# A change to a kernel

A Trainium2 kernel in raw Bass. Each change is traced through the code before it is run; then its result is given, and at the end why.

## The inputs

From the reference program:

~~~python
D_MODEL = 1024
BATCH = 1
SEQ = 256
DEPTH = 2
CHUNK = 64
N_MIXERS = 2
RMS_EPS = 1e-6
SWA_WINDOW = 128
SWA_CHUNKS = SWA_WINDOW // CHUNK
A_HEADS = 16
A_KV_HEADS = 4
A_GROUP = A_HEADS // A_KV_HEADS
A_HEAD_DIM = 64
A_Q_DIM = A_HEADS * A_HEAD_DIM
A_KV_DIM = A_KV_HEADS * A_HEAD_DIM
A_QKV_DIM = A_Q_DIM + 2 * A_KV_DIM
B_QK_HEADS = 8
B_V_HEADS = 16
B_HEAD_DIM = 128
B_QK_DIM = B_QK_HEADS * B_HEAD_DIM
B_V_DIM = B_V_HEADS * B_HEAD_DIM
B_CONV_DIM = 2 * B_QK_DIM + B_V_DIM
B_IN_DIM = B_CONV_DIM + B_V_DIM + 2 * B_V_HEADS
CONV_WIDTH = 4
D_FF_DENSE = 2816
N_EXPERTS = 8
TOP_K = 2
D_FF_EXPERT = 3584
kernel_name = 'hybrid_swa_sink_gdn_moe_trunk'
_drawn_inputs = setup_inputs
def setup_inputs(seed: int = 0) -> dict:
    key = jax.random.key(seed)
    ks = jax.random.split(key, 24)
    n_a = (DEPTH + 1) // 2
    n_b = DEPTH // 2
    f32 = jnp.float32
    def w(k, shape, fan_in):
        return jax.random.normal(k, shape, f32) * (fan_in ** -0.5)
    dt = jnp.exp(jax.random.uniform(ks[9], (n_b, B_V_HEADS), f32, np.log(1e-3), np.log(1e-1)))
    return {
        'x': jax.random.normal(ks[0], (BATCH, SEQ, D_MODEL), f32),
        'norm_g': 1.0 + 0.02 * jax.random.normal(ks[1], (DEPTH, 2, D_MODEL), f32),
        'final_norm_g': 1.0 + 0.02 * jax.random.normal(ks[2], (D_MODEL,), f32),
        'attn_w_qkv': w(ks[3], (n_a, D_MODEL, A_QKV_DIM), D_MODEL),
        'attn_b_qkv': 0.02 * jax.random.normal(ks[4], (n_a, A_QKV_DIM), f32),
        'attn_sinks': 0.5 * jax.random.normal(ks[5], (n_a, A_HEADS), f32),
        'attn_w_o': w(ks[6], (n_a, A_Q_DIM, D_MODEL), A_Q_DIM),
        'dn_w_in': w(ks[7], (n_b, D_MODEL, B_IN_DIM), D_MODEL),
        'dn_conv_w': w(ks[8], (n_b, CONV_WIDTH, B_CONV_DIM), CONV_WIDTH),
        'dn_a_log': jnp.log(jax.random.uniform(ks[10], (n_b, B_V_HEADS), f32, 1.0, 16.0)),
        'dn_dt_bias': dt + jnp.log(-jnp.expm1(-dt)),
        'dn_norm_g': 1.0 + 0.02 * jax.random.normal(ks[11], (n_b, B_HEAD_DIM), f32),
        'dn_w_o': w(ks[12], (n_b, B_V_DIM, D_MODEL), B_V_DIM),
        'ffn_w_gate': w(ks[13], (n_a, D_MODEL, D_FF_DENSE), D_MODEL),
        'ffn_w_up': w(ks[14], (n_a, D_MODEL, D_FF_DENSE), D_MODEL),
        'ffn_w_down': w(ks[15], (n_a, D_FF_DENSE, D_MODEL), D_FF_DENSE),
        'moe_w_router': w(ks[16], (n_b, D_MODEL, N_EXPERTS), D_MODEL),
        'moe_w_gate': w(ks[17], (n_b, N_EXPERTS, D_MODEL, D_FF_EXPERT), D_MODEL),
        'moe_w_up': w(ks[18], (n_b, N_EXPERTS, D_MODEL, D_FF_EXPERT), D_MODEL),
        'moe_w_down': w(ks[19], (n_b, N_EXPERTS, D_FF_EXPERT, D_MODEL), D_FF_EXPERT),
    }
def setup_inputs(seed=0):
    import zlib
    import numpy as np
    out = dict(_drawn_inputs(seed))
    spreads = {}
    factors = {}
    for name, (base, spread) in spreads.items():
        noise = np.random.default_rng([zlib.crc32(name.encode()), seed]).standard_normal(out[name].shape)
        drawn = base * np.exp(spread * noise) if base else spread * noise
        out[name] = jnp.asarray(drawn.astype(out[name].dtype))
    for name, factor in factors.items():
        out[name] = (out[name] * factor).astype(out[name].dtype)
    return out
~~~

## The kernel

This version passes the check below. Parts that the changes do not touch are left out, as marked.

~~~python
from contextlib import ExitStack
import numpy as np
import concourse.bass as bass
from concourse import mybir
ALU = mybir.AluOpType
ACT = mybir.ActivationFunctionType
F32 = mybir.dt.float32
F32R = mybir.dt.float32r
I32 = mybir.dt.int32
U32 = mybir.dt.uint32
AX_X = mybir.AxisListType.X
P = 128
SEQ = 256
TB = SEQ // P
# ... lines 15 to 19 left out
HEADS, KV_HEADS, HD = 16, 4, 64
QKV = (HEADS + 2 * KV_HEADS) * HD
# ... lines 22 to 24 left out
LEVELS = 7
VH = 16
GROUPS = 4
GH = VH // GROUPS
# ... lines 29 to 36 left out
TABLE = {}
def table():
    i, j = np.arange(P)[:, None], np.arange(P)[None, :]
    parts = {
        "ident": i == j,
        "tri": i <= j,
# ... lines 43 to 51 stand in the diff
        at += P
        out.append(a.astype(np.float32))
    return np.ascontiguousarray(np.concatenate(out, axis=1))
def alibi():
    slope = np.exp2(-8.0 * np.arange(1, HEADS + 1, dtype=np.float32) / HEADS)
    dist = np.abs(np.arange(CHUNK)[:, None] + CHUNK - np.arange(2 * CHUNK)[None, :]).astype(np.float32)
    a = -(slope.reshape(PAIRS, 2, 1, 1) * dist).transpose(1, 2, 0, 3).reshape(P, PAIRS, 2 * CHUNK)
    first = a.copy()
    first[:, :, :CHUNK] = -BIG
    return np.ascontiguousarray(np.stack([first, a]).astype(np.float32).reshape(2, P, PAIRS * P))
def trunk(nc, x, norm_g, final_norm_g, w_qkv, b_qkv, sinks, w_o, w_in, conv_w, a_log, dt_bias, dn_norm_g,
# ... lines 63 to 65 left out
    bank = [b[:, :] for b in psum]
    base = (nc.sbuf_base + 63) // 64 * 64
    KB = 1024
    def at(name, n, kb, dt=F32, parts=P):
        return nc.alloc_sbuf_tensor_at(name, [parts, n], dt, offset=base + int(kb * KB))
    raw = at("raw", RAW * PANEL, 0)
    whi = at("whi", SPLIT * PANEL, 48, F32R)
    wlo = at("wlo", SPLIT * PANEL, 72, F32R)
# ... lines 74 to 80 stand in the diff
    squares = at("squares", TB * D, W0 + 4)[:, :].rearrange("p (b d) -> p b d", b=TB)
    qkv = at("qkv", TB * QKV, W0 + 12)[:, :].rearrange("p (b d) -> p b d", b=TB)
    qT = at("qT", HEADS * SEQ, W0 + 24)[0:HD, :].rearrange("p (n h q) -> p n h q", n=NCH, h=HEADS)
    kT = at("kT", KV_HEADS * (CHUNK + SEQ), W0 + 40)[0:HD, :].rearrange("p (h t) -> p h t", h=KV_HEADS)
    abias = at("abias", 2 * PAIRS * P, W0 + 45)[:, :].rearrange("p (n f) -> p n f", n=2)
    bqkv = at("bqkv", QKV, W0 + 53)
    sc = [at(f"sc{n}", PAIRS * P, W0 + kb) for n, kb in enumerate((59, 63, 4, 8))]
    att = at("att", 5 * NCH * 8, W0 + 0)
    pT = at("pT", PAIRS * P, W0 + 67)[:, :].rearrange("p (j c) -> p j c", j=PAIRS)
    vsh = at("vsh", 2 * 256, W0 + 71)[:, :].rearrange("p (n f) -> p n f", n=2)
    hhi = at("hhi", 512, W0 + 16, F32R)
    hlo = at("hlo", 512, W0 + 18, F32R)
    sil = at("sil", 512, W0 + 30)
# ... lines 94 to 100 stand in the diff
    prj_v = at("prj_v", TB * 512, W0 + 4)[:, :].rearrange("p (b d) -> p b d", b=TB)
    attnT, wT = eight("attnT", 28), eight("wT", 32)
    cvall = at("cvall", 8 * SEQ, W0 + 36)[:, :].rearrange("p (n f) -> p n f", n=8)
# ... lines 104 to 114 stand in the diff
    h2hi = at("h2hi", TB * D, W0 + 0, F32R)[:, :].rearrange("p (b d) -> p b d", b=TB)
    h2lo = at("h2lo", TB * D, W0 + 8, F32R)[:, :].rearrange("p (b d) -> p b d", b=TB)
    sel = at("sel", TB * P, W0 + 20, F32R)[:, :].rearrange("p (b s) -> p b s", b=TB)
    selT = at("selT", TB * P, W0 + 21, F32R)
    picked = at("picked", D, W0 + 16)
    yhi = at("yhi", D, W0 + 22, F32R)
    ylo = at("ylo", D, W0 + 26, F32R)
    esil = at("esil", 1024, W0 + 54)
    ehid = at("ehid", 1024, W0 + 58)
    ehhi = at("ehhi", 1024, W0 + 62, F32R)
    ehlo = at("ehlo", 1024, W0 + 66, F32R)
    hTf = at("hTf", KT * SEQ, W0 + 34)[:, :].rearrange("p (k t) -> p k t", k=KT)
    gain3 = at("gain3", D, W0 + 42)
    H3 = at("H3", TB * D, W0 + 46)[:, :].rearrange("p (b d) -> p b d", b=TB)
# ... lines 129 to 154 left out
    wba = at("wba", KT * 2 * VH, W0 + 72.0 - 1)
    npass = at("npass", 1, 131.8125, I32)
    ngain = at("ngain", BH, W0 + 72)
    cwrow = at("cwrow", P, 131.875)
    grow = at("grow", P, 132.875, parts=4 * KT)
    def tb_(name):
        return tabs[:, TABLE[name]:TABLE[name] + P]
    ident = tb_("ident")
    with ExitStack() as ctx:
        def sem(name):
            if name not in sems:
                sems[name] = ctx.enter_context(nc.semaphore(name))
            return sems[name]
# ... lines 168 to 233 left out
                    self.one(self.n, self.n)
                    self.n += 1
        def last_turn(engine):
            again = engine.value_load(npass[0:1, 0:1], min_val=0, max_val=1)
            return again * NE + (NE - 1)
        FILLED = ((2, 3, 4, 5, 6, 7, 7, 8, 9, 10, 11, 12, 12, 12), (2, 3, 4, 5, 6, 8, 9, 10, 11, 12, 13, 14, 15, 16),
# ... lines 240 to 245 stand in the diff
            tile = (2 * g + t) if t < 2 else (8 + 2 * g + t - 2) if t < 4 else (16 + 4 * g + t - 4)
            return convw_v[:, w, tile:tile + 1]
        def group_part(g):
            return oall[g % 2]
        def head_src(f):
            b_ = bank[f % 4][0:HD, :]
# ... lines 252 to 258 left out
        def _(sp):
            x_rows = x[0].rearrange("(b p) d -> p b d", p=P)
            sp.dma_start(ident, tab[:, 0:P]).then_inc(ident_loaded, 16)
# ... lines 262 to 265 left out
            def panel(n, src, free):
                if free is not None:
# ... lines 268 to 279 left out
            sp.dma_start(tabs[:, P:], tab[:, P:]).then_inc(tab_loaded, 16)
# ... lines 281 to 304 left out
            def body(e, it, following):
                def panel_of(i, src):
                    expert_panel(B_MOE + i, it * EP + (B_MOE + i - RAW + 1), src)
                def gate_up(c, e_, at_):
                    n = 2 if c == ECH - 1 else 4
                    for k, w in enumerate((e_gate, e_up)):
                        for i in range(n):
                            panel_of(at_ + k * n + i, in_rows(w, e_, c, i))
                def down(c, at_):
                    for i in range(2 if c == ECH - 1 else 4):
                        r = c * 1024 + i * 256
                        panel_of(at_ + i, down_rows[bass.ds(e * FFE + r, 256), :].unsqueeze(0))
# ... lines 317 to 322 left out
                if following is not None:
# ... lines 324 to 340 left out
        def _(pool):
# ... lines 342 to 350 left out
            def spread_g(g):
                for b in range(TB):
                    f_ = g32[:, b * VH + g * GH:b * VH + g * GH + GH].unsqueeze(2).broadcast_to([P, GH, P])
                    c_ = tb_("tri").unsqueeze(1).broadcast_to([P, GH, P])
                    i = pool.tensor_tensor(gm[:, 4 * b:4 * b + 4, :], c_, f_, ALU.mult)
                i.then_inc(sem("gm_ready"), 1)
            rsqrt(rs, ms, 2, "ms_ready", 1, 1.0 / D)
            for n in range(NCH - 1):
                s3 = sc[n][:, :].rearrange("p (j k) -> p j k", j=PAIRS)
                pool.wait_ge(sem("sums_ready"), n + 1)
                pool.tensor_tensor(s3, s3, rsum[n].unsqueeze(2).broadcast_to([P, PAIRS, P]), ALU.mult)\
# ... lines 362 to 366 left out
            spread_g(0)
            def scaled(g, src0, dst, fac):
                for b in range(TB):
                    s_ = qk[:, 4 * b + src0:4 * b + src0 + 2, :].unsqueeze(2).broadcast_to([P, 2, 2, P])
                    f_ = fac[:, b * VH + g * GH:b * VH + g * GH + GH].rearrange("p (k r) -> p k r", r=2)
                    f_ = f_.unsqueeze(3).broadcast_to([P, 2, 2, P])
# ... lines 373 to 384 stand in the diff
                for b in range(TB):
                    be = beta[:, b * VH + g * GH:b * VH + g * GH + GH].unsqueeze(2).broadcast_to([P, GH, P])
                    i = pool.tensor_tensor(EB[:, 4 * b:4 * b + 4, :], E[:, 4 * b:4 * b + 4, :], be, ALU.mult)
                i.then_inc(sem("EB_ready"), 1)
                pool.wait_ge(sem("qkn_ready"), g + 1)
                scaled(g, 0, qdec, egc)
# ... lines 391 to 402 stand in the diff
                    i = pool.tensor_tensor(z_, z_, ngain[:, :].unsqueeze(1).broadcast_to([P, GH, BH]), ALU.mult)
                i.then_inc(sem("zg_ready"), 1)
                if g + 1 < GROUPS:
                    pool.wait_ge(sem("dTT_psum"), 2 * (LEVELS - 1) * (g + 1))
                    spread_g(g + 1)
                for b in range(TB):
# ... lines 409 to 412 left out
        def _(act):
# ... lines 414 to 418 left out
            def hi(n, v):
# ... lines 420 to 422 left out
                act.copy(slot(whi, n, SPLIT), slot(raw, n, RAW)).then_inc(hi_ready, 1)
# ... lines 424 to 445 left out
            act.copy(vsh[HD:P, 0, :], qkv[0:HD, 0, QKV - 256:])
            act.copy(vsh[0:HD, 1, :], qkv[HD:P, 0, QKV - 256:])
            act.copy(vsh[HD:P, 1, :], qkv[0:HD, 1, QKV - 256:]).then_inc(sem("vsh_ready"), 1)
            hi_panels.upto(4)
            def heads_sb(f0, f1, step):
                for f in range(f0, f1, step):
                    act.wait_ge(sem("head_psum"), f + 1)
                    act.copy(head_dst(f), head_src(f)).then_inc(sem("head_sb"), 1)
# ... lines 454 to 466 left out
            def probs_T(n):
# ... lines 468 to 470 left out
                for h in range(2):
                    i = act.copy(pT[:, 4 * h:4 * h + 4, :], bank[h].rearrange("p (j c) -> p j c", j=4))
                i.then_inc(sem("pT_ready"), 1)
            def attended_hi(n):
                act.wait_ge(sem("oT_psum"), n + 1)
                o_ = bank[2 + n % 2].rearrange("p (j t) -> p j t", j=PAIRS)
                act.copy(xhi[:, :].rearrange("p (j t) -> p j t", j=PAIRS)[:, :, n * CHUNK:(n + 1) * CHUNK], o_)\
# ... lines 478 to 493 left out
            for c in range(FCH + 1):
                if c < FCH:
# ... lines 496 to 503 left out
                    act.copy(hhi[:, :], bank[2]).then_inc(sem("hhi_ready"), 1)
# ... lines 505 to 507 left out
            act.copy(hhi[:, 0:256], wba[:, :]).then_inc(sem("wba_hi"), 1)
# ... lines 509 to 511 left out
            act.copy(hid[0:2 * VH, 0:SEQ], bank[4][0:2 * VH, 0:SEQ]).then_inc(sem("baT_ready"), 1)
# ... lines 513 to 522 left out
            def gate_sums():
                act.wait_ge(sem("gsum_psum"), 1)
                act.activation(egc, bank[5][:, 0:32], ACT.Exp)
                act.copy(gc, bank[5][:, 0:32]).then_inc(sem("gate_act"), 1)
                act.wait_ge(sem("gate_dve"), 3)
                act.activation(etail, etail, ACT.Exp).then_inc(sem("gate_act"), 1)
            def four(n):
                return bank[n].rearrange("p (n f) -> p n f", n=4)
# ... lines 531 to 535 left out
            def outputs_hi(g):
                for f in range(2):
                    act.wait_ge(sem("on_psum"), 2 * g + f + 1)
                    act.copy(onhi[:, f * 512:(f + 1) * 512], bank[f]).then_inc(sem("onhi_ready"), 1)
# ... lines 540 to 546 left out
            for g in range(GROUPS):
# ... lines 548 to 564 left out
                for b in range(TB):
                    i = act.activation(qkT[:, 4 * b:4 * b + 4, :], four(4 + b), ACT.Square)
                i.then_inc(sem("qk_squares"), 1)
                for b in range(TB):
                    i = act.copy(qk[:, 4 * b:4 * b + 4, :], four(4 + b))
# ... lines 570 to 578 left out
                for b in range(TB):
                    i = act.copy(qkT[:, 4 * b:4 * b + 4, :], four(b))
                i.then_inc(sem("qkT_ready"), 1)
                act.wait_ge(sem("qdT_psum"), g + 1)
                for b in range(TB):
                    i = act.copy(qdecT[:, 4 * b:4 * b + 4, :], four(4 + b))
                i.then_inc(sem("qdT_ready"), 1)
# ... lines 586 to 599 stand in the diff
                act.wait_ge(sem("wT_psum"), g + 1)
                for b in range(TB):
                    i = act.copy(wT[:, 4 * b:4 * b + 4, :], four(4 + b))
                i.then_inc(sem("wT_ready"), 1)
                for b in range(TB):
                    act.wait_ge(sem("v_psum"), g * TB + b + 1)
                    act.copy(vnew, bank[2].rearrange("p (h d) -> p h d", h=GH)).then_inc(sem("v_ready"), 1)
                    act.wait_ge(sem("o_psum"), g * TB + b + 1)
                    for h in range(GH):
# ... lines 609 to 615 left out
            for j in range(4):
                act.wait_ge(sem("hT_psum"), 13 + j)
                act.copy(hTf[:, 2 * j:2 * j + 2, :], bank[j].rearrange("p (k t) -> p k t", k=2)).then_inc(sem("hTf_ready"), 1)
            for b in range(TB):
                act.wait_ge(sem("h2_ready"), b + 1)
                act.copy(h2hi[:, b, :], H3[:, b, :]).then_inc(sem("h2hi_ready"), 1)
            def ehi(n, done):
                act.wait_ge(landed[n % RAW], done * (16 * EP // RAW) + 16 * (n // RAW + 1))
                act.wait_ge(panel_used, done * EP + (n - SPLIT + 1))
                act.copy(slot(whi, n, SPLIT), slot(raw, n, RAW)).then_inc(hi_ready, 1)
# ... lines 626 to 630 left out
            def hidden_hi(u, wide_):
                act.wait_ge(sem("ehT_psum"), u + 1)
                for h in range(2 if wide_ else 1):
                    i = act.copy(ehhi[:, h * 512:(h + 1) * 512], bank[6 + h])
                i.then_inc(sem("ehhi_ready"), 1)
            def picked_rows(done):
                for h in range(2):
                    act.wait_ge(sem("pick_psum"), done + (h + 1))
                    act.copy(picked[:, h * 512:(h + 1) * 512], bank[6 + h]).then_inc(sem("picked_ready"), 1)
            def gathered_hi(done):
                for h in range(2):
                    act.wait_ge(sem("gath_psum"), done + (h + 1))
                    act.copy(xhi[:, h * 512:(h + 1) * 512], bank[6 + h]).then_inc(sem("gxhi_ready"), 1)
            def output_hi(used):
                act.wait_ge(panel_used, used)
                for h in range(2):
                    i = act.copy(yhi[:, h * 512:(h + 1) * 512], bank[4 + h])
                i.then_inc(sem("yhi_ready"), 1)
            def body(it, last):
# ... lines 650 to 662 left out
                act.copy(selT[:, :], bank[6][:, 0:256]).then_inc(sem("selT_ready"), 1)
# ... lines 664 to 702 left out
        def _(dve):
# ... lines 704 to 708 left out
            def lo(n, v):
                dve.wait_ge(hi_ready, v + 1)
                dve.tensor_tensor(slot(wlo, n, SPLIT), slot(raw, n, RAW), slot(whi, n, SPLIT).bitcast(F32),
                                  ALU.subtract).then_inc(lo_ready, 1)
# ... lines 713 to 724 left out
            def split_lo(norm):
                for j in range(4):
                    dve.wait_ge(sem("xhi_ready"), 4 * norm + j + 1)
                    for k in range(2 * j, 2 * j + 2):
                        s_ = slice(k * SEQ, (k + 1) * SEQ)
                        i = dve.scalar_tensor_tensor(out=xlo[:, s_], in0=bank[j][:, k % 2 * SEQ:(k % 2 + 1) * SEQ],
                                                     scalar=gcol[:, norm * KT + k:norm * KT + k + 1],
                                                     in1=xhi[:, s_].bitcast(F32), op0=ALU.mult, op1=ALU.subtract)
# ... lines 733 to 768 left out
            def largest(n):
# ... lines 770 to 779 left out
                dve.tensor_tensor(es[n], sink8, mx[n], ALU.subtract).then_inc(sem("max_ready"), 1)
# ... lines 781 to 814 left out
            for c in range(FCH + 1):
                if c < FCH:
# ... lines 817 to 819 left out
                    for b in range(TB):
                        s_ = slice(b * 256, b * 256 + 256)
# ... lines 822 to 826 left out
                    dve.tensor_tensor(hlo[:, :], bank[2], hhi[:, :].bitcast(F32), ALU.subtract)\
# ... lines 828 to 832 left out
            dve.tensor_tensor(hlo[:, 0:256], wba[:, :], hhi[:, 0:256].bitcast(F32), ALU.subtract).then_inc(sem("wba_lo"), 1)
# ... lines 834 to 842 left out
            two = lambda t: t.rearrange("p (b h) -> p b h", b=TB)
            twice = lambda t: t.unsqueeze(1).broadcast_to([P, TB, VH])
            dve.tensor_scalar(beta, beta, 1.0, None, ALU.add)
            link(dve.tensor_tensor(two(sa), a2, twice(dtb), ALU.add))
# ... lines 847 to 851 left out
            dve.scalar_tensor_tensor(out=two(g32), in0=two(sb_), scalar=-1.0, in1=twice(alog),
# ... lines 853 to 856 left out
            dve.tensor_tensor(etail, bank[5][:, 32:64], gc, ALU.subtract).then_inc(sem("gate_dve"), 1)
# ... lines 858 to 862 left out
            dve.tensor_tensor(w3, w3, gcol[:, 3 * KT:4 * KT].unsqueeze(2).broadcast_to([P, KT, NE]), ALU.mult)
# ... lines 864 to 870 left out
            def outputs_lo(g):
                for f in range(2):
                    dve.wait_ge(sem("onhi_ready"), 2 * g + f + 1)
                    s_ = slice(f * 512, (f + 1) * 512)
                    dve.tensor_tensor(onlo[:, s_], bank[f], onhi[:, s_].bitcast(F32), ALU.subtract).then_inc(sem("onlo_ready"), 1)
# ... lines 876 to 894 left out
            for g in range(GROUPS):
# ... lines 896 to 904 left out
                dve.tensor_reduce(ss8, qkT, AX_X, ALU.add).then_inc(sem("qk_sums"), 1)
                dve.wait_ge(sem("R_psum"), g + 1)
                for b in range(TB):
                    col = gc[:, b * VH + g * GH:b * VH + g * GH + GH].unsqueeze(2).broadcast_to([P, GH, P])
                    i = dve.tensor_tensor(E[:, 4 * b:4 * b + 4, :], bank[b].rearrange("p (n f) -> p n f", n=4), col, ALU.subtract)
# ... lines 910 to 916 left out
                dve.tensor_tensor(qk, qk, r8.unsqueeze(2).broadcast_to([P, 8, P]), ALU.mult).then_inc(sem("qkn_ready"), 1)
                dve.wait_ge(sem("back_psum"), 2 * g + 2)
                for b in range(TB):
                    be = beta[:, b * VH + g * GH:b * VH + g * GH + GH].unsqueeze(2).broadcast_to([P, GH, P])
# ... lines 921 to 928 left out
                def shared(b, m):
                    kk = bank[2 + b].rearrange("p (k m f) -> p k m f", k=2, m=2)[:, :, m, :]
                    return kk.unsqueeze(2).broadcast_to([P, 2, 2, P])
                def by_pairs(t, b):
                    return t[:, 4 * b:4 * b + 4, :].rearrange("p (k r) f -> p k r f", r=2)
                for b in range(TB):
                    i = dve.tensor_tensor(by_pairs(A, b), shared(b, 1), by_pairs(EB, b), ALU.mult)
                i.then_inc(sem("A_ready"), 1)
                dve.wait_ge(sem("A_ready"), g + 1)
                level0 = tb_("level0").unsqueeze(1).broadcast_to([P, GH, P])
                eye = ident.unsqueeze(1).broadcast_to([P, GH, P])
                for b in range(TB):
                    dve.tensor_tensor(T[:, 4 * b:4 * b + 4, :], A[:, 4 * b:4 * b + 4, :], level0, ALU.mult)\
                        .then_inc(sem("T0_ready"), 1)
                dve.wait_ge(sem("masked"), g + 1)
                for b in range(TB):
                    i = dve.tensor_tensor(by_pairs(attnT, b), shared(b, 0), by_pairs(E, b), ALU.mult)
                i.then_inc(sem("attn_ready"), 1)
                dve.wait_ge(sem("attn_ready"), g + 1)
                for b in range(TB):
# ... lines 949 to 967 stand in the diff
                for b in range(TB):
                    if b == 0:
                        dve.wait_ge(sem("s_psum"), g + 1)
                        dve.tensor_copy(S, bank[3].rearrange("p (h d) -> p h d", h=GH)).then_inc(sem("S_ready"), 1)
                    elif g + 1 < GROUPS:
                        z_scaled(g + 1)
                    dve.wait_ge(sem("rs_ready"), 3 + 3 * g + 2 + b)
                    o3 = otmp[b][:, :].rearrange("p (h d) -> p h d", h=GH)
                    link(dve.tensor_tensor(o3, bank[b].rearrange("p (h d) -> p h d", h=GH),
                                           r8[:, 4 * b:4 * b + 4].unsqueeze(2).broadcast_to([P, GH, BH]), ALU.mult))
# ... lines 978 to 999 left out
            for b in range(TB):
                dve.wait_ge(sem("h2hi_ready"), b + 1)
                i = dve.tensor_tensor(h2lo[:, b, :], H3[:, b, :], h2hi[:, b, :].bitcast(F32), ALU.subtract)
            i.then_inc(sem("h2lo_ready"), 1)
            def elo(n, done):
                dve.wait_ge(hi_ready, done * EP + (n + 1))
                dve.tensor_tensor(slot(wlo, n, SPLIT), slot(raw, n, RAW), slot(whi, n, SPLIT).bitcast(F32),
                                  ALU.subtract).then_inc(lo_ready, 1)
            def hidden(u, used, wide_):
                dve.wait_ge(sem("esil_ready"), u + 1)
                dve.wait_ge(panel_used, used)
                for h in range(2 if wide_ else 1):
                    s_ = slice(h * 512, (h + 1) * 512)
                    i = dve.tensor_tensor(ehid[:, s_], bank[2 + h], esil[:, s_], ALU.mult)
                i.then_inc(sem("ehid_ready"), 1)
            def hidden_lo(u, wide_):
                dve.wait_ge(sem("ehhi_ready"), u + 1)
                for h in range(2 if wide_ else 1):
                    s_ = slice(h * 512, (h + 1) * 512)
                    i = dve.tensor_tensor(ehlo[:, s_], bank[6 + h], ehhi[:, s_].bitcast(F32), ALU.subtract)
                i.then_inc(sem("ehlo_ready"), 1)
            def select(turn):
                for b in range(TB):
                    i = dve.tensor_scalar(sel[:, b, :], tb_("iota"), pos[:, b, bass.ds(turn, 1)], None, ALU.is_equal)
                i.then_inc(sem("sel_ready"), 1)
            def gathered_lo(done):
                for h in range(2):
                    dve.wait_ge(sem("gxhi_ready"), done + (h + 1))
                    s_ = slice(h * 512, (h + 1) * 512)
                    dve.tensor_tensor(xlo[:, s_], bank[6 + h], xhi[:, s_].bitcast(F32), ALU.subtract)\
                        .then_inc(sem("gxlo_ready"), 1)
            def output_lo(it):
                dve.wait_ge(sem("yhi_ready"), it + 1)
                for h in range(2):
                    s_ = slice(h * 512, (h + 1) * 512)
                    i = dve.tensor_tensor(ylo[:, s_], bank[4 + h], yhi[:, s_].bitcast(F32), ALU.subtract)
# ... lines 1036 to 1098 left out
            for b in range(TB):
                dve.tensor_scalar(oh1[:, b * NE:(b + 1) * NE], tb_("iota")[:, 0:NE], i3[:, b, 0:1], None, ALU.is_equal)
# ... lines 1101 to 1151 left out
        def _(pe):
# ... lines 1153 to 1222 left out
            pe.transpose(bank[4][:, 4 * KT:4 * KT + P], cwrow[:, :], ident).then_inc(sem("rows_psum"), 1)
# ... lines 1224 to 1245 left out
            def scores(n_, j0, j1):
                if n_ >= 2:
                    pe.wait_ge(sem("score_sb"), n_ - 1)
# ... lines 1249 to 1259 left out
            def attend(c):
# ... lines 1261 to 1264 left out
                for kv in range(KV_HEADS):
                    v_ = qkv[:, c // 2, QKV - 256 + kv * HD:QKV - 256 + (kv + 1) * HD] if c % 2 else \
# ... lines 1267 to 1338 left out
            def project(g, i):
# ... lines 1340 to 1350 left out
                if m < 2:
                    for k in range(KT):
                        if g == 0 and i == 0 and k % 2 == 0:
                            pe.wait_ge(sem("xlo_ready"), 8 + k // 2 + 1)
                        i_ = triple(bank[6 + b][:, m * 256:(m + 1) * 256], *xT(k, b), nn, slice(k * 256, (k + 1) * 256),
                                    k == 0, k == KT - 1)
                else:
                    for k in range(4):
                        kt = m % 2 * 4 + k
                        i_ = triple(bank[6 + b], *xT(kt, b), nn, slice(k * 512, (k + 1) * 512), kt == 0, kt == KT - 1)
                if b == 1:
                    i_.then_inc(panel_used, 1)
            def output(g, i, o_):
# ... lines 1364 to 1367 left out
                for k in range(4):
                    s_ = slice(k * SEQ + b * P, k * SEQ + (b + 1) * P)
                    i_ = triple(o_, onhi[:, s_], onlo[:, s_], nn, slice(k * 512, (k + 1) * 512), k == 0, k == 3)
# ... lines 1371 to 1385 left out
            def outputs_T(g):
                pe.wait_ge(sem("o_done"), TB * (g + 1))
                for f in range(2):
                    for kk in range(2):
                        for b in range(TB):
                            i = pe.transpose(bank[f][:, kk * SEQ + b * P:kk * SEQ + (b + 1) * P],
                                             group_part(g)[:, b, (2 * f + kk) * P:(2 * f + kk + 1) * P], ident)
# ... lines 1393 to 1404 left out
            for g in range(GROUPS):
# ... lines 1406 to 1417 left out
                for half in range(2):
                    pe.wait_ge(sem(("prj_qk_ready", "prj_v_ready")[half]), g + 1)
                    for t in range(4 * half, 4 * half + 4):
                        src = (group_part(g), prj_v)[half]
                        for b in range(TB):
                            i = pe.transpose(conv_src(t)[:, b * P:(b + 1) * P], src[:, b, t % 4 * P:(t % 4 + 1) * P], ident)
# ... lines 1424 to 1434 left out
                for t in range(4):
                    for b in range(TB):
                        i = pe.transpose(bank[4 + b][:, t * P:(t + 1) * P], cvall[:, t, b * P:(b + 1) * P], ident)
# ... lines 1438 to 1442 left out
                for b in range(TB):
                    i = pe.matmul(bank[b], tb_("ones"), gm[:, 4 * b:4 * b + 4, :], start=True, stop=True)
                i.then_inc(sem("R_psum"), 1)
                pe.wait_ge(sem("convs_ready"), 2 * g + 2)
                for t in range(4):
                    for b in range(TB):
                        i = pe.transpose(bank[2 + b][:, t * P:(t + 1) * P], cvall[:, 4 + t, b * P:(b + 1) * P], ident)
# ... lines 1450 to 1453 left out
                for b in range(TB):
                    for t in range(4):
                        i = pe.transpose(bank[b][:, t * P:(t + 1) * P], qk[:, 4 * b + t, :], ident)
# ... lines 1457 to 1460 left out
                for b in range(TB):
                    for kh in range(2):
                        kq = qkT[:, 4 * b:4 * b + 4, :].rearrange("p (m k) f -> p k m f", m=2)[:, kh]
                        i = pe.matmul(bank[2 + b][:, kh * 256:(kh + 1) * 256], qkT[:, 4 * b + 2 + kh, :], kq,
# ... lines 1465 to 1467 left out
                for m in range(8):
                    i = pe.transpose(bank[4 + m // 4][:, m % 4 * P:(m % 4 + 1) * P], qdec[:, m, :], ident)
                i.then_inc(sem("qdT_psum"), 1)
                filling(5)
                for b in range(TB):
                    pe.wait_ge(sem("T0_ready"), 2 * g + b + 1)
                    for h in range(GH):
                        i = pe.transpose(bank[b][:, h * P:(h + 1) * P], T[:, 4 * b + h, :], ident)
                    i.then_inc(sem("TT0_psum"), 1)
                filling(6)
                pe.wait_ge(sem("qdT_ready"), g + 1)
# ... lines 1479 to 1513 stand in the diff
                    i = pe.matmul(bank[4 + m // 4][:, m % 4 * P:(m % 4 + 1) * P], kbe[:, m, :], TT[:, m, :], start=True, stop=True)
                i.then_inc(sem("wT_psum"), 1)
                filling(13)
                for b in range(TB):
                    pe.wait_ge(*((sem("S_ready"), g + 1) if b else (sem("wT_ready"), g + 1)))
                    for h in range(GH):
                        o_ = bank[2][:, h * P:(h + 1) * P]
                        m = 4 * b + h
                        i = pe.matmul(o_, TT[:, m, :], vb[:, m, :], start=True, stop=b == 0)
# ... lines 1523 to 1526 left out
                    if b == 0:
                        for h in range(GH):
                            i = pe.matmul(bank[3][:, h * P:(h + 1) * P], ktail[:, h, :], vnew[:, h, :], start=True, stop=True)
                        i.then_inc(sem("s_psum"), 1)
                    for h in range(GH):
# ... lines 1532 to 1555 left out
            pe.matmul(bank[0][:, 0:3 * NE], tb_("tri"), own, start=True, stop=False)
            pe.matmul(bank[0][:, 0:3 * NE], tb_("ones"), earlier, start=False, stop=True).then_inc(sem("rank_psum"), 1)
# ... lines 1558 to 1561 left out
            def gate_up(n0, done, first, end):
                for j in range(first, end):
# ... lines 1564 to 1566 left out
                    for k in range(2):
                        kt = 2 * i + k
                        for h in range(2):
                            at_ = k * 1024 + h * 512
                            last = triple(bank[2 * m + h], *gxT(kt), n, slice(at_, at_ + 512), kt == 0, kt == KT - 1)
                    last.then_inc(panel_used, 1)
            def gate_up_half(n0, done, first, end):
                for j in range(first, end):
# ... lines 1575 to 1577 left out
                    for k in range(4):
                        kt = 4 * i + k
                        last = triple(bank[2 * m], *gxT(kt), n, slice(k * 512, (k + 1) * 512), kt == 0, kt == KT - 1)
                    last.then_inc(panel_used, 1)
            def down(n0, done, u, m0, m1, first, last):
                pe.wait_ge(sem("ehlo_ready"), u + 1)
                for m in range(m0, m1):
                    n = n0 + m
                    pe.wait_ge(lo_ready, done * EP + (n + 1))
                    for k in range(2):
                        s_ = slice((2 * m + k) * P, (2 * m + k + 1) * P)
                        for h in range(2):
                            i = triple(bank[4 + h], ehhi[:, s_], ehlo[:, s_], n, slice(k * 1024 + h * 512, k * 1024 + (h + 1) * 512),
                                       first and m == 0 and k == 0, last and m == m1 - 1 and k == 1)
                    i.then_inc(panel_used, 1)
            def hidden_T(u, wide_):
                pe.wait_ge(sem("ehid_ready"), u + 1)
                for k in range(8 if wide_ else 4):
                    i = pe.transpose(bank[6 + k // 4][:, k % 4 * P:(k % 4 + 1) * P], ehid[:, k * P:(k + 1) * P], ident)
                i.then_inc(sem("ehT_psum"), 1)
            def pick(tokens):
                pe.wait_ge(sem("sel_ready"), tokens + 1)
                for h in range(2):
                    s_ = slice(h * 512, (h + 1) * 512)
# ... lines 1602 to 1605 left out
            def gather(done):
                for h in range(2):
                    pe.wait_ge(sem("picked_ready"), done + (h + 1))
                    for k in range(4):
                        d_ = slice((4 * h + k) * P, (4 * h + k + 1) * P)
                        i = pe.transpose(bank[6 + h][:, k * P:(k + 1) * P], picked[:, d_], ident)
                    i.then_inc(sem("gath_psum"), 1)
            def scatter(k):
                b, h = divmod(k, 2)
                s_, t_ = slice(h * 512, (h + 1) * 512), selT[:, b * P:(b + 1) * P]
                pe.matmul(bank[6 + k % 2], t_, yhi[:, s_], start=True, stop=False)
                pe.matmul(bank[6 + k % 2], t_, ylo[:, s_], start=False, stop=True).then_inc(sem("comb_psum"), 1)
            def body(it, last):
# ... lines 1619 to 1631 left out
                for b in range(TB):
                    i = pe.transpose(bank[6][:, b * P:(b + 1) * P], sel[:, b, :].bitcast(F32), ident)
# ... lines 1634 to 1695 left out
~~~

## The check

Each version is built for the chip and then run in the instruction-level simulator with its race detector on. The run must end, and the outputs must be finite and agree with the reference within bounds. A version can fail by a data race, a semaphore race, a deadlock, NaN or inf, wrong values, a read of memory that it has not written, or a refusal by the build. The simulator fills memory that was never written with NaN and refuses most reads of bytes that still belong to an earlier tile.

## Change 1, to the kernel above

~~~diff
--- before.py
+++ after.py
@@ -43,9 +43,9 @@
         "ones": (i >= 0) & (j >= 0),
         "iota": j + 0 * i,
     }
-    for n in range(LEVELS):
-        s = 1 << n
-        parts[f"level{n}"] = (i // (2 * s) == j // (2 * s)) & (i // s % 2 == 1) & (j // s % 2 == 0)
+    parts["level0"] = (i // 2 == j // 2) & (i % 2 == 1) & (j % 2 == 0)
+    for n in range(1, LEVELS - 1):
+        parts[f"level{n}"] = (i % 64 >> n) == (j % 64 >> n)
     at, out = 0, []
     for name, a in parts.items():
         TABLE[name] = at
@@ -74,7 +74,7 @@
     xhi = at("xhi", 2048, 96, F32R)
     xlo = at("xlo", 2048, 104, F32R)
     X = at("X", TB * D, 112)[:, :].rearrange("p (b d) -> p b d", b=TB)
-    tabs = at("tabs", 11 * P, 120)
+    tabs = at("tabs", 10 * P, 120)
     par = at("par", 964, 128)
     S = at("S", GH * BH, 131.875)[:, :].rearrange("p (h d) -> p h d", h=GH)
     W0 = 133.875
@@ -94,7 +94,7 @@
     hid = at("hid", 512, W0 + 32)
     def eight(name, kb):
         return at(name, 8 * P, W0 + kb)[:, :].rearrange("p (n f) -> p n f", n=8)
-    kbe, qdec, off0 = eight("kbe", 0), eight("qdec", 4), eight("off0", 8)
+    kbe, qdec = eight("kbe", 0), eight("qdec", 4)
     oall = [at(f"oall{n}", TB * 512, W0 + 12 + 4 * n)[:, :].rearrange("p (b d) -> p b d", b=TB) for n in range(2)]
     onhi = at("onhi", 4 * SEQ, W0 + 20, F32R)
     onlo = at("onlo", 4 * SEQ, W0 + 24, F32R)
@@ -104,11 +104,13 @@
     qdecT, ktail = eight("qdecT", 36), eight("ktail", 40)
     qk = eight("qk", 44)
     vb = eight("vb", 48)
-    qkT, off1 = eight("qkT", 52), eight("off1", 52)
+    qkT = eight("qkT", 52)
     A = eight("A", 56)
     EB, T = eight("EB", 60), eight("T", 60)
     E, TT = eight("E", 64), eight("TT", 64)
-    gm, Pm = eight("gm", 68), eight("Pm", 68)
+    gm = eight("gm", 68)
+    Tc = at("Tc", GH * P, W0 + 8)[:, :].rearrange("p (h f) -> p h f", h=GH)
+    Pc = at("Pc", GH * 64, W0 + 68)[:, :].rearrange("p (h f) -> p h f", h=GH)
     vnew = at("vnew", GH * BH, W0 + 0)[:, :].rearrange("p (h d) -> p h d", h=GH)
     osq = at("osq", 512, W0 + 8)
     otmp = [at(f"otmp{b}", 512, W0 + kb) for b, kb in enumerate((10, 2))]
@@ -240,6 +242,8 @@
                   (2, 3, 4, 5, 6, 8, 9, 10, 11, 12, 13, 14, 15, 16), (0, 0, 1, 2, 3, 4, 4, 4, 4, 4, 4, 4, 4, 4))
         AHEAD = ((4, 5, 6, 6, 7, 7, 8, 8, 9, 9), (4, 5, 6, 7, 8, 8, 9, 9, 10, 11), (4, 5, 6, 7, 8, 8, 9, 9, 10, 11),
                  (3, 3, 4, 4, 4, 4, 4, 4, 4, 4))
+        def of_blocks(t, lv, odd):
+            return t.rearrange("p (g two c) -> p g two c", two=2, c=1 << lv)[:, :, odd, :]
         def conv_src(t):
             return bank[(4, 5, 2, 3)[t // 2]][:, t % 2 * SEQ:(t % 2 + 1) * SEQ]
         def tap(g, t, w):
@@ -373,12 +377,6 @@
                     d_ = dst[:, 4 * b:4 * b + 4, :].rearrange("p (k r) f -> p k r f", r=2)
                     i = pool.tensor_tensor(d_, s_, f_, ALU.mult)
                 i.then_inc(sem("scaled"), 1)
-            def off_diagonal(g, lv):
-                o = off0 if lv % 2 else off1
-                if lv >= 3:
-                    pool.wait_ge(sem("P_psum"), (g * (LEVELS - 1) + lv - 2) * 2)
-                m_ = tb_(f"level{lv}").unsqueeze(1).broadcast_to([P, 8, P])
-                pool.tensor_tensor(o, A, m_, ALU.mult).then_inc(sem("off_ready"), 1)
             for g in range(GROUPS):
                 rsqrt(r8, ss8, 8, "qk_sums", g + 1, 1.0)
                 pool.wait_ge(sem("decay_ready"), g + 1)
@@ -391,12 +389,8 @@
                 pool.wait_ge(sem("EB_ready"), g + 1)
                 pool.tensor_tensor(E, E, tb_("tri").unsqueeze(1).broadcast_to([P, 8, P]), ALU.mult).then_inc(sem("masked"), 1)
                 pool.wait_ge(sem("A_ready"), g + 1)
-                off_diagonal(g, 1)
-                off_diagonal(g, 2)
                 scaled(g, 2, kbe, ebeta)
                 scaled(g, 2, ktail, etail)
-                for lv in range(3, LEVELS):
-                    off_diagonal(g, lv)
                 pool.wait_ge(sem("z_ready"), g + 1)
                 for b in range(TB):
                     z_ = group_part(g)[:, b, :].rearrange("p (h d) -> p h d", h=GH)
@@ -586,14 +580,10 @@
                 ahead(2)
                 for lv in range(1, LEVELS):
                     u = g * (LEVELS - 1) + lv - 1
-                    for b in range(TB):
-                        act.wait_ge(sem("P_psum"), 2 * u + b + 1)
-                        act.copy(Pm[:, 4 * b:4 * b + 4, :], four(2 + b)).then_inc(sem("P_ready"), 1)
-                    if lv < LEVELS - 1:
-                        v_ = g * (LEVELS - 2) + lv - 1
-                        for b in range(TB):
-                            act.wait_ge(sem("T_psum"), 2 * v_ + b + 1)
-                            act.copy(T[:, 4 * b:4 * b + 4, :], four(b)).then_inc(sem("T_ready"), 1)
+                    for q in range(2):
+                        act.wait_ge(sem("T_psum"), 2 * u + q + 1)
+                        act.copy(Tc[:, 2 * q:2 * q + 2, :], bank[q][:, 0:256].rearrange("p (h f) -> p h f", h=2))\
+                            .then_inc(sem("T_ready"), 1)
                     if more and lv == 1:
                         projected(g + 1, 1)
                     ahead(2 + lv)
@@ -949,19 +939,27 @@
                     dve.wait_ge(sem("TT0_psum"), 2 * g + b + 1)
                     dve.tensor_tensor(TT[:, 4 * b:4 * b + 4, :], eye, bank[b].rearrange("p (n f) -> p n f", n=4), ALU.subtract)\
                         .then_inc(sem("TT0_ready"), 1)
-                for b in range(TB):
-                    t_ = T[:, 4 * b:4 * b + 4, :]
-                    dve.tensor_tensor(t_, eye, t_, ALU.subtract).then_inc(sem("T1_ready"), 1)
                 ahead(2)
                 for lv in range(1, LEVELS):
                     u = g * (LEVELS - 1) + lv - 1
-                    for b in range(TB):
-                        dve.wait_ge(sem("dTT_psum"), 2 * u + b + 1)
-                        t_ = TT[:, 4 * b:4 * b + 4, :]
-                        if lv == 1:
-                            dve.wait_ge(sem("TT0_ready"), 2 * g + b + 1)
-                        dve.tensor_tensor(t_, t_, bank[4 + b].rearrange("p (n f) -> p n f", n=4), ALU.subtract)\
-                            .then_inc(sem("TT_ready"), 1)
+                    for q in range(2):
+                        dve.wait_ge(sem("P_psum"), 2 * u + q + 1)
+                        p_ = bank[2 + q][:, 0:128].rearrange("p (h f) -> p h f", h=2)
+                        if lv < LEVELS - 1:
+                            same = tb_(f"level{lv}")[:, 0:64].unsqueeze(1).broadcast_to([P, 2, 64])
+                            i = dve.tensor_tensor(Pc[:, 2 * q:2 * q + 2, :], p_, same, ALU.mult)
+                        else:
+                            i = dve.tensor_copy(Pc[:, 2 * q:2 * q + 2, :], p_)
+                        i.then_inc(sem("P_ready"), 1)
+                    if lv == 1:
+                        dve.wait_ge(sem("TT0_ready"), 2 * g + 2)
+                    for q in range(2):
+                        dve.wait_ge(sem("dTT_psum"), 2 * u + q + 1)
+                        for b in range(TB):
+                            for h in (2 * q, 2 * q + 1):
+                                d_ = bank[2 + 2 * b + q][:, (h % 2) * 64:(h % 2 + 1) * 64].rearrange("p (g c) -> p g c", c=1 << lv)
+                                t_ = of_blocks(TT[:, 4 * b + h, :], lv, 1)
+                                dve.tensor_tensor(t_, t_, d_, ALU.subtract).then_inc(sem("TT_ready"), 1)
                     if g and lv == 3:
                         add_outputs(g - 1, 1, lambda b, h: 6 + b).then_inc(sem("outputs_added"), 1)
                     ahead(2 + lv)
@@ -1479,35 +1477,33 @@
                 pe.wait_ge(sem("attn_ready"), g + 1)
                 for lv in range(1, LEVELS):
                     u = g * (LEVELS - 1) + lv - 1
-                    o = off0 if lv % 2 else off1
-                    pe.wait_ge(sem("off_ready"), u + 1)
-                    for b in range(TB):
+                    for q in range(2):
                         if lv == 1:
-                            pe.wait_ge(sem("TT0_ready"), 2 * g + b + 1)
+                            pe.wait_ge(sem("TT0_ready"), 2 * g + 2)
                         else:
-                            pe.wait_ge(sem("TT_ready"), 2 * (u - 1) + b + 1)
-                        for h in range(GH):
-                            i = pe.matmul(bank[2 + b][:, h * P:(h + 1) * P], o[:, 4 * b + h, :], TT[:, 4 * b + h, :],
-                                          start=True, stop=True)
+                            pe.wait_ge(sem("TT_ready"), 8 * (u - 1) + 4 * q + 4)
+                        for h in (2 * q, 2 * q + 1):
+                            for b in range(TB):
+                                i = pe.matmul(bank[2 + q][64 * b:64 * b + 64, h % 2 * 64:(h % 2 + 1) * 64],
+                                              of_blocks(A[:, 4 * b + h, :], lv, 0), of_blocks(TT[:, 4 * b + h, :], lv, 1),
+                                              start=True, stop=True)
                         i.then_inc(sem("P_psum"), 1)
+                        for h in (2 * q, 2 * q + 1):
+                            for b in range(TB):
+                                i = pe.transpose(bank[q][64 * b:64 * b + 64, h % 2 * P:(h % 2 + 1) * P],
+                                                 of_blocks(TT[:, 4 * b + h, :], lv, 0), ident)
+                        i.then_inc(sem("T_psum"), 1)
                     filling(6 + lv)
-                    for b in range(TB):
-                        pe.wait_ge(sem("P_ready"), 2 * u + b + 1)
-                        if lv > 1:
-                            pe.wait_ge(sem("T_ready"), 2 * (g * (LEVELS - 2) + lv - 2) + b + 1)
-                        else:
-                            pe.wait_ge(sem("T1_ready"), 2 * g + b + 1)
-                        for h in range(GH):
-                            i = pe.matmul(bank[4 + b][:, h * P:(h + 1) * P], T[:, 4 * b + h, :], Pm[:, 4 * b + h, :],
-                                          start=True, stop=True)
+                    for q in range(2):
+                        pe.wait_ge(sem("P_ready"), 2 * u + q + 1)
+                        pe.wait_ge(sem("T_ready"), 2 * u + q + 1)
+                        for h in (2 * q, 2 * q + 1):
+                            for b in range(TB):
+                                k_ = slice(64 * b, 64 * b + 64)
+                                i = pe.matmul(bank[2 + 2 * b + q][:, h % 2 * 64:(h % 2 + 1) * 64], Tc[k_, h, :], Pc[k_, h, :],
+                                              start=True, stop=True)
                         i.then_inc(sem("dTT_psum"), 1)
-                    if lv < LEVELS - 1:
-                        for b in range(TB):
-                            pe.wait_ge(sem("TT_ready"), 2 * u + b + 1)
-                            for h in range(GH):
-                                i = pe.transpose(bank[b][:, h * P:(h + 1) * P], TT[:, 4 * b + h, :], ident)
-                            i.then_inc(sem("T_psum"), 1)
-                pe.wait_ge(sem("TT_ready"), 2 * (LEVELS - 1) * (g + 1))
+                pe.wait_ge(sem("TT_ready"), 8 * (LEVELS - 1) * (g + 1))
                 pe.wait_ge(sem("scaled"), 3 * g + 3)
                 pe.wait_ge(sem("vb_ready"), g + 1)
                 for m in range(8):
~~~

### Trace

1. The hunks, in order.
- Table: `level0` is kept. `level1`..`level5` become same-block masks modulo 64, and `level6` goes.
- `tabs` shrinks from 11 to 10 blocks of P.
- `off0`, `off1` and `Pm` go. `Tc` (W0+8, 2 KiB) and `Pc` (W0+68, 1 KiB) appear.
- `of_blocks` is added: every second block of 1<<lv columns.
- Pool: `off_diagonal`, its `P_psum` waits and `off_ready` go.
- Act: copies banks 0 and 1 into `Tc` on `T_psum`, incrementing `T_ready`, at all six levels.
- DVE: `T1_ready` goes. DVE masks banks 2 and 3 into `Pc`, then subtracts banks 2..5 from odd columns of TT, with 8 `TT_ready` per level.
- PE: compact P, compact transpose, K=64 products.

2. Table size. The names are ident, tri, ones, iota, level0 and level1..level5, which is 10, equal to `10 * P`. `level6` would be asked for only at lv=6, and there the code takes the `else` branch, `tensor_copy`. `i % 64 >> n` parses as (i%64)>>n. This closes for the printed users; the declaration of `tab` is left out.

3. Algebra. The old code formed P = A_off^T TT and then TT -= T^T P. New P is `of_blocks(A,lv,0)`^T times `of_blocks(TT,lv,1)`, giving 64 x 64. Could unmasked A contribute wrong terms? At lv=1, TT is block diagonal in blocks of 2, with exact zeros elsewhere (eye minus a transpose of A*level0). Compact column c therefore sums only k in its own odd block, so P[x,c] is exact when x and c share a pair, and a stray otherwise. The compact index is pair*2+offset, so `(i%64>>1)==(j%64>>1)` keeps exactly the same pair. Middle, lv=3: blocks of 8, compact >>3, the same rule. Last, lv=6: one pair, x in 0..63, c from 64..127, and TT there has rows 64..127 only, so no mask is needed. Closed.

4. Could unmasked A carry inf? The old `tensor_tensor(o, A, m_, ALU.mult)` over whole A would turn inf into NaN through a zero mask, and those NaNs entered a matmul. The old kernel passed, so A is finite over its whole extent. Zeros of TT times finite A stay zero.

5. Second product. `Tc[k,r]` = TT[r, even column k] from the transpose. `matmul(Tc[k_,h,:], Pc[k_,h,:])` sums over k to give [128,64], which is T^T P on odd columns. For odd-block rows r, TT[r, even columns] is zero while the matrix is still block diagonal, so nothing is disturbed. `d_` is 64 columns as (g c), and `t_` is 128/(2c) groups of c: 32x2 at lv=1, 8x8 at lv=3, 1x64 at lv=6. Shapes agree.

6. Layout. P for head h, block b lies in bank 2+q, partitions 64b.., columns h%2*64. DVE reads `[:, 0:128]` as (2,64) into `Pc[:, 2q:2q+2]`. The transpose lies in bank q, columns h%2*128, and Act reads 0:256 as (2,128). All partitions of a q's two heads are written before that q's K=64 reads, so no unwritten byte is met.

7. Operand legality. Outputs start at partition 0 or 64 with M=64, and K=64 operands both start at 64b; the Trainium skill's tensor-engine page ties the tile position to those starts at 0/32/64/96. Stationary operands are now [128,G,c] with dim 0 still the partition. The transpose input has 64 elements per partition against 64 output partitions. Does the builder accept a multi-dim stationary operand? The Trainium skill's SBUF page measured TensorE's stationary operand with later steps, so hardware takes it. A builder assertion cannot be excluded from the printed lines.

8. Row tiles. The Trainium skill's PSUM page warns that two row tiles may not write one bank at once. For q=0, b=0 goes to bank 2 and b=1 to bank 4; for q=1, banks 3 and 5, from `bank[2 + 2 * b + q]`. P and the transposes use all rows and differ in column tile only. Each P or dTT is a single start/stop matmul, so clearing bits of the bank harms no open sum.

9. Semaphore counts. With g=0, lv=1, u=0: P_psum and T_psum reach 1 then 2, and DVE waits 1, 2, as does Act. P_ready and T_ready likewise, then dTT_psum 1, 2. TT_ready rises by 4 per q, 8 per level. At lv=2, u=1, PE waits 4 (q=0) and 8 (q=1), which matches. At g=1, lv=4: u=9, PE waits 68 and 72, and nine finished levels give 72. End of g=3: 8*6*4=192, matching the final wait. Pool's `dTT_psum` wait 12(g+1) still equals 2 per level times 6.

10. PSUM reuse. Banks 0 and 1 at lv=1 held T0 transposes; `TT0_ready` 2g+2 says both were read. Later, the previous level's T_ready 1 and 2 were both waited on before dTT. Bank 2+q gets dTT only after P_ready of that q, and the next P only after TT_ready 8(u-1)+4q+4, which includes the b=0 and b=1 subtracts. At lv=1, banks 2 and 3 held the kk products, released by `attn_ready`, and banks 4 and 5 held qdec transposes, released by `qdT_ready`. Fillings write 6+b. No bank is shared across engines at one time.

11. SBUF reuse. PE now reads A directly; DVE itself waited `A_ready` before issuing the instruction that raises `attn_ready`, so PE's wait covers A. The next A write follows DVE's last dTT_psum wait, hence all P reads. Pc rewrites follow dTT_psum of both q at the previous level. Tc rewrites follow T_psum of this level, and PE matmuls complete in program order, so the previous reads are over.

12. Pc against gm, both at W0+68: DVE writes Pc after R_psum (gm read), and Pool's next gm follows the twelfth dTT_psum of the group. Closed by `pool.wait_ge(sem("dTT_psum"), ...)`.

13. Tc at W0+8..10 against osq at the same bytes: osq's users stand in left-out lines. In the printed structure the squares come after `wT_psum`, by which time Tc's last PE read is done; prj_v ends at W0+8 and otmp[0] begins at W0+10. The old off0 overlapped osq and otmp[0] as well and was written by Pool earlier in the group.

14. Same-engine hazard on TT: the DVE in-place subtract at lv reads its own lv-1 writes. dTT_psum for q implies PE waited TT_ready for that q. At lv=1, `dve.wait_ge(sem("TT0_ready"), 2 * g + 2)` covers it. PE's reads of odd and even columns for both q come before dTT q=0 in the queue.

15. Removed waits. T is no longer rewritten, and its only reader is the T0 transpose, finished before dTT; Pool's EB of the next group comes after the spread wait. `kbe` and `ktail` previously followed only the unguarded levels 1 and 2, so they lose nothing. The z scaling still waits `z_ready`. Act's `ahead(2 + lv)` can now run before dTT, but the guards in its body are left out. `projected(g+1,1)` fills prj_v over qdec, whose PE reads preceded the `qdT_psum` that Act waited on.

16. Cycle check. PE issues P and T for both q, needing only the previous level's TT_ready; DVE waits both P_psum before either dTT, which PE can supply. Filling stays between P and dTT, and `ahead(1+lv)` still precedes it on DVE and Act. No cycle appears.

17. Weighing: algebra, counts, banks and overlays close. The riskiest new access is PE writing dTT into bank 2+q over P, closed by `pe.wait_ge(sem("P_ready"), 2 * u + q + 1)`. What is left is builder acceptance of the strided stationary and transpose operands, and the hidden users. The forecast is a pass.

Verdict before the run: it passes the check (chance of passing: 84 in 100).

### Result

The version was refused by the build.

~~~text
AssertionError: matmul: the stationary operand (lhsT) lowers to [[1024, 128], [4, 32], [1, 2]], which must be a [K, M] pattern with exactly one free dimension (got 3 dims including the partition dim); slice or rearrange lhsT so its free dims merge (the compiler back end: "RHS AP can only have one free dimension")
  line 1689, in kernel: trunk(nc, *args)
  line 1149, in trunk: @block.tensor
  line 1487, in _: i = pe.matmul(bank[2 + q][64 * b:64 * b + 64, h % 2 * 64:(h % 2 + 1) * 64],
~~~

## Trying a fix

Step 7 named this risk and left it open. The refusal is of `of_blocks(A[:, 4 * b + h, :], lv, 0)` at lv=1: [1024, 128] is the partition dim, and [4, 32], [1, 2] are 32 blocks of 2 columns. The compact transpose, `in.T @ identity`, gives its data the same form. Both need packed columns; Pool can pack A, DVE TT.

~~~diff
--- before.py
+++ after.py
@@ -112,4 +112,6 @@
     Tc = at("Tc", GH * P, W0 + 8)[:, :].rearrange("p (h f) -> p h f", h=GH)
     Pc = at("Pc", GH * 64, W0 + 68)[:, :].rearrange("p (h f) -> p h f", h=GH)
+    Te = at("Te", 8 * 64, W0 + 70)[:, :].rearrange("p (n f) -> p n f", n=8)
+    Ac = [at(f"Ac{n}", 8 * 64, W0 + 52 + 2 * n)[:, :].rearrange("p (n f) -> p n f", n=8) for n in range(2)]
     vnew = at("vnew", GH * BH, W0 + 0)[:, :].rearrange("p (h d) -> p h d", h=GH)
     osq = at("osq", 512, W0 + 8)
@@ -245,4 +247,7 @@
         def of_blocks(t, lv, odd):
             return t.rearrange("p (g two c) -> p g two c", two=2, c=1 << lv)[:, :, odd, :]
+        def pack_even(engine, dst, src, lv):
+            s_ = src.rearrange("p n (g two c) -> p n g two c", two=2, c=1 << lv)[:, :, :, 0, :]
+            return engine.tensor_copy(dst.rearrange("p n (g c) -> p n g c", c=1 << lv), s_)
         def conv_src(t):
             return bank[(4, 5, 2, 3)[t // 2]][:, t % 2 * SEQ:(t % 2 + 1) * SEQ]
@@ -378,4 +383,8 @@
                     i = pool.tensor_tensor(d_, s_, f_, ALU.mult)
                 i.then_inc(sem("scaled"), 1)
+            def off_diagonal(g, lv):
+                if lv >= 3:
+                    pool.wait_ge(sem("P_psum"), (g * (LEVELS - 1) + lv - 2) * 2)
+                pack_even(pool, Ac[lv % 2], A, lv).then_inc(sem("off_ready"), 1)
             for g in range(GROUPS):
                 rsqrt(r8, ss8, 8, "qk_sums", g + 1, 1.0)
@@ -390,6 +399,10 @@
                 pool.tensor_tensor(E, E, tb_("tri").unsqueeze(1).broadcast_to([P, 8, P]), ALU.mult).then_inc(sem("masked"), 1)
                 pool.wait_ge(sem("A_ready"), g + 1)
+                off_diagonal(g, 1)
+                off_diagonal(g, 2)
                 scaled(g, 2, kbe, ebeta)
                 scaled(g, 2, ktail, etail)
+                for lv in range(3, LEVELS):
+                    off_diagonal(g, lv)
                 pool.wait_ge(sem("z_ready"), g + 1)
                 for b in range(TB):
@@ -940,4 +953,12 @@
                     dve.tensor_tensor(TT[:, 4 * b:4 * b + 4, :], eye, bank[b].rearrange("p (n f) -> p n f", n=4), ALU.subtract)\
                         .then_inc(sem("TT0_ready"), 1)
+                def pack_TT(q, lv):
+                    for b in range(TB):
+                        m_ = slice(4 * b + 2 * q, 4 * b + 2 * q + 2)
+                        i = pack_even(dve, Te[:, m_, :], TT[:, m_, :], lv)
+                    i.then_inc(sem("Te_ready"), 1)
+                dve.wait_ge(sem("TT0_ready"), 2 * g + 2)
+                for q in range(2):
+                    pack_TT(q, 1)
                 ahead(2)
                 for lv in range(1, LEVELS):
@@ -961,4 +982,7 @@
                                 t_ = of_blocks(TT[:, 4 * b + h, :], lv, 1)
                                 dve.tensor_tensor(t_, t_, d_, ALU.subtract).then_inc(sem("TT_ready"), 1)
+                        if lv < LEVELS - 1:
+                            dve.wait_ge(sem("TT_ready"), 8 * u + 4 * q + 4)
+                            pack_TT(q, lv + 1)
                     if g and lv == 3:
                         add_outputs(g - 1, 1, lambda b, h: 6 + b).then_inc(sem("outputs_added"), 1)
@@ -1483,8 +1507,10 @@
                         else:
                             pe.wait_ge(sem("TT_ready"), 8 * (u - 1) + 4 * q + 4)
+                        pe.wait_ge(sem("off_ready"), u + 1)
+                        pe.wait_ge(sem("Te_ready"), 2 * u + q + 1)
                         for h in (2 * q, 2 * q + 1):
                             for b in range(TB):
                                 i = pe.matmul(bank[2 + q][64 * b:64 * b + 64, h % 2 * 64:(h % 2 + 1) * 64],
-                                              of_blocks(A[:, 4 * b + h, :], lv, 0), of_blocks(TT[:, 4 * b + h, :], lv, 1),
+                                              Ac[lv % 2][:, 4 * b + h, :], of_blocks(TT[:, 4 * b + h, :], lv, 1),
                                               start=True, stop=True)
                         i.then_inc(sem("P_psum"), 1)
@@ -1492,5 +1518,5 @@
                             for b in range(TB):
                                 i = pe.transpose(bank[q][64 * b:64 * b + 64, h % 2 * P:(h % 2 + 1) * P],
-                                                 of_blocks(TT[:, 4 * b + h, :], lv, 0), ident)
+                                                 Te[:, 4 * b + h, :], ident)
                         i.then_inc(sem("T_psum"), 1)
                     filling(6 + lv)
~~~

`Ac` and `Te` give each stationary operand one free dim of 64. `off_ready` rises once a level and `Te_ready` twice, matching PE's waits. `Ac` takes the old off1 bytes, rewritten after `P_psum` of two levels before; `Te` fills W0+70 to W0+72, inside gm, rewritten after `dTT_psum`. New risks are the four-dim copies, the strided moving operand and faults that the refusal hid in the left-out lines. The counts and overlays close, so a pass is likelier than not. Chance of passing: 77 in 100.

The patched version was refused by the build.

~~~text
DOES NOT COMPILE: (Matmult: I-6597)Source Kernel "kernel:"File "kernel.py",line 1519 [INTERNAL_ERROR] [NCC_IBIR151] PSUM partition on transpose matrix multiplication outputs must be 0, got partition 64 instead!
[cut]
~~~

### A second try, on top of the first

The first fault is gone: the operand assertion no longer appears. Another that it hid now shows, at kernel line 1519; the message is cut. It wants PSUM partition 0 for a transpose's output and got 64. Change 1 writes `bank[q][64 * b:64 * b + 64, ...]`, so b=0 starts at 0 and b=1 at 64. The `Pm` era transposes all began at 0. The printed matmuls into 64 are no transposes and are not what the message names. A repair can place block 1's even columns on partitions 64 to 127 from an output that starts at 0. If `Te` holds, per head, the 64 columns of b=0 and then those of b=1, one 128-column transpose fills partitions 64b+k with TT[r, even column k], which is the layout `Tc[k_, h, :]` reads.

~~~diff
--- before.py
+++ after.py
@@ -112,5 +112,5 @@
     Tc = at("Tc", GH * P, W0 + 8)[:, :].rearrange("p (h f) -> p h f", h=GH)
     Pc = at("Pc", GH * 64, W0 + 68)[:, :].rearrange("p (h f) -> p h f", h=GH)
-    Te = at("Te", 8 * 64, W0 + 70)[:, :].rearrange("p (n f) -> p n f", n=8)
+    Te = at("Te", GH * P, W0 + 70)[:, :].rearrange("p (h f) -> p h f", h=GH)
     Ac = [at(f"Ac{n}", 8 * 64, W0 + 52 + 2 * n)[:, :].rearrange("p (n f) -> p n f", n=8) for n in range(2)]
     vnew = at("vnew", GH * BH, W0 + 0)[:, :].rearrange("p (h d) -> p h d", h=GH)
@@ -956,5 +956,5 @@
                     for b in range(TB):
                         m_ = slice(4 * b + 2 * q, 4 * b + 2 * q + 2)
-                        i = pack_even(dve, Te[:, m_, :], TT[:, m_, :], lv)
+                        i = pack_even(dve, Te[:, 2 * q:2 * q + 2, 64 * b:64 * b + 64], TT[:, m_, :], lv)
                     i.then_inc(sem("Te_ready"), 1)
                 dve.wait_ge(sem("TT0_ready"), 2 * g + 2)
@@ -1516,7 +1516,5 @@
                         i.then_inc(sem("P_psum"), 1)
                         for h in (2 * q, 2 * q + 1):
-                            for b in range(TB):
-                                i = pe.transpose(bank[q][64 * b:64 * b + 64, h % 2 * P:(h % 2 + 1) * P],
-                                                 Te[:, 4 * b + h, :], ident)
+                            i = pe.transpose(bank[q][:, h % 2 * P:(h % 2 + 1) * P], Te[:, h, :], ident)
                         i.then_inc(sem("T_psum"), 1)
                     filling(6 + lv)
~~~

Each transpose now reads 128 packed columns and writes 128 partitions from 0, the form used elsewhere in the kernel. `Te` keeps its 2 KiB, and `Te_ready` and `T_psum` keep their counts, since each rises once per q. What remains is whether the build takes matmul outputs at partition 64 and operands at partition 64, and whether the simulator finds a race or an overlay in left-out lines. The ordering closes in the printed lines. Chance of passing: 80 in 100.

The patched version passed the check.

The patched version passes: packed operands and transposes from partition 0 cure both refusals for the check; it was not run on a chip. Pool again passes over `A` once a level, now copying half its columns, and DVE gains copies. At `lv` = 6 the columns of `A` are one run already and need no packing; `Te` is still needed there, since it sets the columns of `b` = 0 and `b` = 1 side by side for one transpose. PE's `Te_ready` wait could follow the P products, which do not read `Te`.

## Why change 1 failed

The first message gives the rule: a stationary operand has exactly one free dimension. Levels 2 to 5 break it as `lv` = 1 does; at `lv` = 6 one group of 64 is a single run. The old `o[:, 4 * b + h, :]` and `TT[:, 4 * b + h, :]` were contiguous rows and so never met it. The moving operand `of_blocks(TT[:, 4 * b + h, :], lv, 1)` stays strided and is accepted.

The second rule comes from the second message and here concerns the float32 transpose: its PSUM output starts at partition 0. The replaced transposes wrote `bank[b][:, h * P:(h + 1) * P]`, which starts there. The matmuls with outputs at partition 64 pass in the patched version. Packing `b` = 0 and `b` = 1 side by side in `Te` lets one transpose fill both halves.

On a chip. The build refuses this version, so no program exists and nothing reaches a chip.

The trace in hindsight. Step 7 fell short twice. It asked "Does the builder accept a multi-dim stationary operand?", answered with "so hardware takes it" and left the builder's part open. The measurement it cited concerns where a later step of one row lands, not how many free dims a stationary operand may have. Writing out the pattern at `lv` = 1 gives two free dims that do not merge. It also passed every output at "partition 0 or 64" under the tile position rule, without setting the transposes apart from the matmuls.

The printed code held both contrasts. Stationary operands such as `qkT[:, 4 * b + 2 + kh, :]` were single runs, while the multi-dim `kq` was a moving operand. The printed transposes began at partition 0.

Step 17 named the strided operands as a risk and still forecast a pass; it did not name the transpose's start. The counts in step 9 recompute correctly for the failing version.

To carry over. When a change feeds a matmul a strided or block-selected view as `lhsT`, or transposes one, write its [step, count] list at the smallest level and check that the free dims merge into one. Acceptance of such a view as moving operand says nothing about the stationary side. Check a transpose's output start apart from a matmul's: for a float32 transpose, as here, it must be PSUM partition 0, even where a matmul may start at 64.
